# A change to a kernel

A Trainium2 kernel in raw Bass. Each change is traced through the code before it is run; then its result is given, and at the end why.

## The inputs

From the reference program:

~~~python
D_MODEL = 1024
BATCH = 1
SEQ = 1024
DEPTH = 1
CTX_LEN = 256
GRID_W = 64
ROPE_THETA = 10000.0
NORM_EPS = 1e-6
Q_BLOCK = 128
A_HEADS = 4
A_HEAD_DIM = 64
A_WIDTH = A_HEADS * 2 * A_HEAD_DIM
B_HEADS = 8
B_NOPE = 64
B_ROPE = 32
B_VDIM = 64
B_Q_RANK = 256
B_KV_RANK = 128
B_WIDTH = B_HEADS * B_VDIM
MIX_WIDTH = A_WIDTH + B_WIDTH
IN_WIDTH = 3 * A_WIDTH + B_Q_RANK + B_KV_RANK + B_ROPE
SPLIT_POINTS = (A_WIDTH, 2 * A_WIDTH, 3 * A_WIDTH, 3 * A_WIDTH + B_Q_RANK,
                3 * A_WIDTH + B_Q_RANK + B_KV_RANK)
FFN_HIDDEN = -(-8 * D_MODEL // (3 * 256)) * 256
HEAD_DIM = 128
DN_HEADS = D_MODEL // 256
DN_WIDTH = DN_HEADS * HEAD_DIM
CONV_WIDTH = 4
CHUNK = 64
SWA_GROUPS = ((128, 1), (512, 4), (2048, 16))
N_GROUPS = 3
SWA_HEADS = D_MODEL // 256
SWA_WIDTH = SWA_HEADS * HEAD_DIM
ROPE_DIM = HEAD_DIM // 4
ROPE_THETA_2 = 500000.0
N_BRANCHES = 2
EPS = 1e-6
NEG_INF = -1e30
IN_COLS = sum(IN_SIZES)
_drawn_inputs = setup_inputs
def setup_inputs(seed=0):
    out = dict(first_inputs(seed))
    for name, value in second_inputs(seed + 1).items():
        if name != "x":
            out[name + "_2"] = value
    return out
def setup_inputs(seed=0):
    import zlib
    import numpy as np
    out = dict(_drawn_inputs(seed))
    spreads = {}
    factors = {'b_ada': 4.157,
     'q_a_norm': 8.0,
     'kv_a_norm': 8.0,
     'w_q_up': 2.717,
     'diff_lambda': 4.982,
     'diff_subln': 5.815,
     'norm_w_2': 5.251,
     'dn_dt_bias_2': 8.0,
     'dn_norm_w_2': 8.0,
     'q_norm_w_2': 8.0,
     'k_norm_w_2': 8.0}
    for name, (base, spread) in spreads.items():
        noise = np.random.default_rng([zlib.crc32(name.encode()), seed]).standard_normal(out[name].shape)
        drawn = base * np.exp(spread * noise) if base else spread * noise
        out[name] = __import__('jax').numpy.asarray(drawn.astype(out[name].dtype))
    for name, factor in factors.items():
        out[name] = (out[name] * factor).astype(out[name].dtype)
    return out
~~~

## The kernel

This version passes the check below. Parts that the changes do not touch are left out, as marked.

~~~python
import math
from contextlib import ExitStack
import numpy as np
import concourse.bass as bass
from concourse import mybir
F32 = mybir.dt.float32
F32R = mybir.dt.float32r
ALU = mybir.AluOpType
ACT = mybir.ActivationFunctionType
AX_X = mybir.AxisListType.X
ds = bass.ds
P = 128
D = 1024
KT = D // P
LAT, CTX = 1024, 256
TOK = LAT + CTX
NQ = LAT // P
NKEY = TOK // P
BANK = 512
# ... lines 20 to 26 left out
SCALE_A = 64.0 ** -0.5
SCALE_B = 96.0 ** -0.5
SCALE_S = 128.0 ** -0.5
DN = 4
GROUPS = ((128, 1), (512, 4), (2048, 16))
PAD = 8
LEVELS = 7
# ... lines 34 to 38 left out
ROW_AT = {}
for _name, _n in ROWS:
    ROW_AT[_name] = sum(n for _, n in ROWS[:len(ROW_AT)])
# ... lines 42 to 64 left out
    for lv in range(1, LEVELS):
# ... lines 66 to 100 left out
        for kt in range(max(0, n + 1 - SPAN[g]), n + 1):
# ... lines 102 to 108 left out
def build(nc, t):
    ctx = ExitStack()
    sem = lambda name: ctx.enter_context(nc.semaphore(name))
# ... lines 112 to 120 left out
    level = [consts[:, 6 + n, :] for n in range(LEVELS)]
    pcol = at("pcol", 7808, 144)
# ... lines 123 to 158 left out
    pt = at("pt", A0 + 26112, TOK)
# ... lines 160 to 176 left out
    pt_b = at("pt_b", A0 + 27648, TOK)
    st_b = at("st_b", A0 + 29600, 2, 4)
    qs_b = at("qs_b", A0 + 29696, LAT)
    v_b = at("v_b", A0 + 30720, NKEY, 512)
# ... lines 181 to 203 left out
    qkv = at("qkv", A0, 12, LAT)
# ... lines 205 to 207 left out
    dn = at("dn", A0 + 40400, DN, LAT)
    heads = lambda name, n: at(name, A0 + n, DN, P)
    st_qkv = at("st_qkv", A0 + 12288, 12, P)
    eg, dc, db, u_t, a_t = (heads(n, 13824 + 512 * j) for j, n in enumerate(("eg", "dc", "db", "u_t", "a_t")))
    kbg, ktail, vbeta, qg = (heads(n, 16384 + 512 * j) for j, n in enumerate(("kbg", "ktail", "vbeta", "qg")))
    tt, tm, ym, u_s, w_t, v_new, state, o_n, gx, s_dec = (heads(n, 34816 + 512 * j) for j, n in enumerate(
# ... lines 214 to 223 left out
    g_c, e_gc, beta_eg, tail, o_ss = (at(n, A0 + 40328 + 8 * j, 4) for j, n in enumerate(("g_c", "e_gc", "beta_eg", "tail", "o_ss")))
# ... lines 225 to 250 left out
    ps = ctx.enter_context(nc.psum_tensor("ps", [P, 8 * BANK], F32))
    bank = lambda b, n=BANK: ps[:, b * BANK:b * BANK + n]
    x_scratch = nc.dram_tensor("x_scratch", [P, KT, LAT], F32, kind="Internal").ap()
    FREE = 1
# ... lines 255 to 288 left out
    dve_did, dve_link, dve_enter, dve_leave = chain(nc.vector, dve_step)
    act_did, act_link, act_enter, act_leave = chain(nc.scalar, act_step)
# ... lines 291 to 293 left out
    def norm(x, nk, pieces, u, rs, gain, shift, hi, lo, out=None):
        before, before_split = norm_pieces
# ... lines 296 to 299 left out
        def norm_act(act):
            for p, (o, n, which) in enumerate(pieces):
# ... lines 302 to 307 left out
                nc.scalar.activation(rs[:, 0:n], rs[:, 0:n], ACT.Exp, scale=-0.5).then_inc(norm_rooted, 1)
# ... lines 309 to 320 left out
        def norm_dve(dve):
            for p, (o, n, which) in enumerate(pieces):
# ... lines 323 to 337 left out
                nc.vector.tensor_tensor(view(lo, o, n), u[:, 0:nk, 0:n],
                                        view(hi, o, n).bitcast(F32), ALU.subtract).then_inc(norm_finished, 1)
        return norm_act, norm_pe, norm_dve, before
    eps_col = at("eps_col", 8600, 1)
# ... lines 342 to 354 left out
    def gemm(pe, m, s, hi, lo, pieces, first=None):
        pe.wait_ge(w_split[s], m + 1)
        for k in range(KT):
            for n_pass, (w, a) in enumerate(((w_hi, hi), (w_hi, lo), (w_lo, hi))):
# ... lines 359 to 362 left out
    two = lambda b: [(b, 0, 512), (b + 1, 512, 512)]
    three = lambda b: two(b) + [(b + 2, 1024, 256)]
    tmp_full, rope_done, rot_done = pair("tmp_full"), pair("rope_done"), pair("rot_done")
    v_full, v_turned, v_kept = pair("v_full"), pair("v_turned"), pair("v_kept")
    c_kept = sem("c_kept")
    q_staged, scores_ready, maxed, e_ready = sem("q_staged"), sem("scores_ready"), sem("maxed"), sem("e_ready")
    mixed, turned, pt_dve, pt_act = sem("mixed"), sem("turned"), sem("pt_dve"), sem("pt_act")
    o_kept = sem("o_kept")
    qb_staged, b_scores, b_maxed, b_e, b_turned = sem("qb_staged"), sem("b_scores"), sem("b_maxed"), sem("b_e"), sem("b_turned")
    b_pt0, b_pt1, b_pt2, b_av, b_kept = sem("b_pt0"), sem("b_pt1"), sem("b_pt2"), sem("b_av"), sem("b_kept")
    up_in, up_hi, up_split = sem("up_in"), sem("up_hi"), sem("up_split")
    kr_rot, vb_mm, vb_kept = sem("kr_rot"), sem("vb_mm"), sem("vb_kept")
    qb_mm, qb_tmp, qb_rot, qb_done, kb_mm, kb_kept = (sem(n) for n in ("qb_mm", "qb_tmp", "qb_rot", "qb_done", "kb_mm", "kb_kept"))
    cat_scaled, cat_turned, cat_taken, cat_rounded = sem("cat_scaled"), pair("cat_turned"), pair("cat_taken"), pair("cat_rounded")
# ... lines 377 to 386 left out
    w_out2_v = t["w_out_2"].rearrange("l (k p) n -> p (l k) n", p=P)
    x_rows, ctx_rows = t["x"].rearrange("b n d -> (b n) d"), t["ctx"].rearrange("b n d -> (b n) d")
    lam_summed, lam_exp, o_mm, att_ready = sem("lam_summed"), sem("lam_exp"), sem("o_mm"), sem("att_ready")
# ... lines 390 to 397 stand in the diff
    win_in, zs_in, pt_even, pt_odd = S("win_in", "zs_in", "pt_even", "pt_odd")
    split_hi = sem("split_hi")
    xp_in, y_stored = pair("xp_in"), pair("y_stored")
    A_TILES = A_HEADS * NQ
    y_mm, y_masked, z_mm, tt_new, t_new, uw_mm, uw_kept, ws_mm, v_new_ready = (
        scores_ready, maxed, e_ready, mixed, turned, pt_dve, pt_act, o_mm, o_kept)
    B_TILES = B_HEADS * NQ
    s_mm, s_masked, s_exp, so_mm, so_kept, so_scaled, so_turned, s_turned = (
        b_scores, b_maxed, b_e, b_av, b_kept, b_pt0, b_pt1, b_pt2)
    qk_in, qk_mm, qk_rooted, qk_done, vs_in, vs_turned, vs_done = (
        qb_mm, qb_rot, qb_tmp, qb_done, kb_mm, kb_kept, qb_staged)
# ... lines 409 to 421 left out
    zeroed, w_rounded, wd_rounded = sem("zeroed"), pair("w_rounded"), pair("wd_rounded")
    block = ctx.enter_context(nc.Block())
    @block.sync
    def _(sp):
# ... lines 426 to 434 left out
        for name, n in ROWS:
# ... lines 436 to 438 left out
            sp.dma_start(param_rows[ROW_AT[name]:ROW_AT[name] + n, 0, :], src).then_inc(params_in, 16)
        sp.dma_start(param_rows[0:48, 1, :], t["conv_w_2"].rearrange("l j o (f n) -> (l j o f) n", n=P)).then_inc(params_in, 16)
        sp.dma_start(lam_in[:, :, :, :].rearrange("p a b n -> p (a b n)"),
                     t["diff_lambda"].rearrange("l a n -> l (a n)").broadcast_to([P, 256])).then_inc(small_in, 16)
        sp.dma_start(alog[:, :], t["dn_a_log_2"].broadcast_to([P, 4])).then_inc(small_in, 16)
        sp.dma_start(dtb[:, :], t["dn_dt_bias_2"].broadcast_to([P, 4])).then_inc(small_in, 16)
# ... lines 445 to 538 left out
    def _(pool):
# ... lines 540 to 544 left out
        def split_chunk(m, s, raw, hi, lo, loaded, used, rounded, split):
            flat = lambda w: w[:, s, :, :].rearrange("p k n -> p (k n)")
# ... lines 547 to 570 left out
    def _(act):
        act.wait_ge(lam_summed, 1)
        nc.scalar.activation(lam_e[:, :], lam_e[:, :], ACT.Exp).then_inc(lam_exp, 1)
        act.wait_ge(params_turned, 2)
        nc.scalar.activation(pcol[:, 0:N_ROWS], bank(6, N_ROWS), ACT.Copy)
        nc.scalar.activation(pcol[:, CONV_AT:CONV_AT + 48], bank(7, 48), ACT.Copy).then_inc(pcol_ready, 1)
        act.wait_ge(pcol_ready, 1)
        nc.scalar.activation(silu_c[:, :, :].rearrange("p k w -> p w k"),
                             pcol[:, 48:64].rearrange("p (w k) -> p w k", w=2), ACT.Silu).then_inc(silu_ready, 1)
        with act.Fori(0, 5) as i:
            for s in range(2):
                act.wait_ge(x_turned[s], i + 1)
                nc.scalar.activation(xt5[:, 0:4, ds(i * 256 + s * P, P)],
                                     bank(2 * s).rearrange("p (k n) -> p k n", k=4), ACT.Copy).then_inc(xt_act[s], 1)
# ... lines 585 to 588 left out
        for m, keys, n0 in ((M_Q, False, 0), (M_K, True, 2)):
            with act.Fori(0, 2) as i:
                for s in range(2):
                    act.wait_ge(w_done[s], i + m + 1)
                    act.wait_ge(rope_done[s], i + n0 + FREE)
                    if keys:
                        nc.scalar.activation(k_a[:, ds(i * 2 + s, 1), LAT:TOK], bank(3 * s + 2, CTX).rearrange("p (k n) -> p k n", k=1), ACT.Copy)
                    nc.scalar.activation(rope_tmp[:, s, :], bank(3 * s, LAT), ACT.Copy).then_inc(tmp_full[s], 1)
        meet(act, "proj_q")
        with act.Fori(0, 2) as i:
            for s in range(2):
                act.wait_ge(w_done[s], i + M_V + 1)
                nc.scalar.activation(v_tmp[:, s, :], bank(3 * s, TOK), ACT.Copy).then_inc(v_full[s], 1)
        meet(act, "proj_v")
        for s in range(2):
            act.wait_ge(w_done[s], M_C + 1)
            nc.scalar.activation(cq[:, s, :], bank(3 * s, LAT), ACT.Copy).then_inc(c_kept, 1)
        for s, dst in enumerate((ckv[:, :], kr[0:BD, :])):
            act.wait_ge(w_done[s], M_C + 2)
            nc.scalar.activation(dst, ps[0:BD if s else P, 3 * s * BANK:3 * s * BANK + TOK], ACT.Copy)
        meet(act, "proj_c")
        def square_output(h, qt):
            act.wait_ge(o_kept, h * NQ + qt + 1 + FREE)
            nc.scalar.activation(sq_junk[:, qt % 2, :], att[:, qt, ds(h * P, P)], ACT.Square, accum_out=st_a[:, ds(h * NQ + qt, 1)])
# ... lines 613 to 619 stand in the diff
                act.wait_ge(maxed, h * NQ + qt + 1)
                for w in range(2):
                    last = nc.scalar.activation(e_a[:, qt % 2, w, :], ps[:, w * TOK:(w + 1) * TOK], ACT.Exp,
                                                bias=st_m[:, qt % 2, w:w + 1], scale=SCALE_A,
                                                accum_out=st_s[:, qt % 2, w:w + 1])
                last.then_inc(e_ready, 1)
# ... lines 626 to 637 left out
        nc.scalar.activation(kvup_hi[:, :], kvup_raw[:, :], ACT.Copy).then_inc(up_hi, 1)
        meet(act, "prep_b")
        for g in range(2):
            for h in range(4):
# ... lines 642 to 645 left out
                nc.scalar.activation(tmp_b[0:BD, h % 2, :], ps[0:BD, 0:LAT], ACT.Copy).then_inc(qb_tmp, 1)
                act.wait_ge(kb_mm, n + 1)
                nc.scalar.activation(k_b[0:NOPE, h, :], ps[0:NOPE, 4 * BANK:4 * BANK + TOK], ACT.Copy).then_inc(kb_kept, 1)
            meet(act, f"heads_b{g}")
            with act.Fori(0, 4) as h:
                act.wait_ge(b_kept, h * NQ + g * 32 + FREE)
# ... lines 652 to 659 stand in the diff
                    if qt:
                        take_transposes(qt - 1)
                    act.wait_ge(b_maxed, n + 1)
                    nc.scalar.activation(e_b[:, qt % 2, :], bank(b, TOK), ACT.Exp, bias=st_b[:, qt % 2, 0:1],
                                         scale=SCALE_B, accum_out=st_b[:, qt % 2, 1:2]).then_inc(b_e, 1)
                take_transposes(NQ - 1)
            meet(act, f"attn_b{g}")
        act_link(nc.scalar.activation(st_a[:, :], st_a[:, :], ACT.Ln, bias=eps_col[:, 0:1], scale=1.0 / P))
        nc.scalar.activation(st_a[:, :], st_a[:, :], ACT.Exp, scale=-0.5).then_inc(cat_scaled, 1)
        for f in range(KT):
            s = f % 2
            act.wait_ge(cat_taken[s], f // 2 + 1)
            nc.scalar.activation(cat_hi[:, f, :], cat_t[:, s, :], ACT.Copy).then_inc(cat_rounded[s], 1)
# ... lines 673 to 676 left out
        def gate_and_round(i):
# ... lines 678 to 681 left out
            for s in range(2):
                act.wait_ge(wd_done[1], i)
                act.wait_ge(up_mixed[s], i + 1)
                nc.scalar.activation(hid_hi[:, s, :], hid[:, s, :], ACT.Copy).then_inc(hid_rounded[s], 1)
# ... lines 686 to 694 left out
        with act.Fori(0, 6) as i:
            for s in range(2):
                act.wait_ge(w_done[s], i + M_DN + 1)
                act.wait_ge(conv_done[s], i + CAT_PAIRS)
                nc.scalar.activation(conv_in[:, s, PAD:PAD + LAT], bank(2 * s, LAT), ACT.Copy).then_inc(conv_full[s], 1)
# ... lines 700 to 709 left out
        nc.scalar.activation(w_ba_hi[:, :, :], w_ba[:, :, :], ACT.Copy).then_inc(ba_hi, 1)
        meet(act, "dn_proj")
        with act.Fori(0, 4) as i:
# ... lines 713 to 717 left out
            for s in range(2):
                act.wait_ge(d_summed[s], i + 1 + V_PAIRS)
                act_link(nc.scalar.activation(rs_d[:, s, :], bank(2 * s, LAT), ACT.Ln, bias=eps_col[:, 0:1], scale=float(P)))
                nc.scalar.activation(rs_d[:, s, :], rs_d[:, s, :], ACT.Exp, scale=-0.5).then_inc(d_rooted[s], 1)
            act_leave(2, 4)
        act.wait_ge(ba_kept, 1)
        nc.scalar.activation(beta[:, :, :], gb[:, :, 0:4], ACT.Exp, scale=-1.0)
        nc.scalar.activation(ealog[:, :], alog[:, :], ACT.Exp)
        act.wait_ge(g_abs, 1)
        nc.scalar.activation(g_e[:, :, :], g_e[:, :, :], ACT.Exp, scale=-1.0).then_inc(gb_exp, 1)
        act.wait_ge(g_one, 1)
# ... lines 729 to 756 stand in the diff
            def root(j):
                act.wait_ge(qk_mm, h * 6 + j + 1 + B_HEADS)
                act.wait_ge(qk_done, h * 6 + j + B_HEADS)
                act_link(nc.scalar.activation(rs_s[:, :], bank(4, LAT), ACT.Ln, bias=eps_col[:, 0:1]))
                nc.scalar.activation(rs_s[:, :], rs_s[:, :], ACT.Exp, scale=-0.5).then_inc(qk_rooted, 1)
            act.wait_ge(so_kept, h * NQ + B_TILES + FREE)
            for c in range(10):
                s = c % 2
                act.wait_ge(w_done[s], h * 5 + M_SWA + c // 2 + 1)
                if c < 6:
                    if c >= 2:
                        act.wait_ge(qk_done, h * 6 + c - 1 + B_HEADS)
                    norm_w = ROW_AT["q_norm_w_2"] + c
                    nc.scalar.activation(tmp_s[:, s, :], bank(2 * s, LAT), ACT.Copy, scale=pcol[:, norm_w:norm_w + 1])
                    nc.scalar.activation(sq_s[:, s, :], bank(2 * s, LAT), ACT.Square).then_inc(qk_in, 1)
                elif c < 9:
# ... lines 773 to 776 left out
                    nc.scalar.activation(tmp_s[:, s, :], bank(2 * s, LAT), ACT.Copy).then_inc(vs_in, 1)
# ... lines 778 to 782 left out
            for n in range(NQ):
# ... lines 784 to 786 left out
                nc.scalar.activation(s_m[:, s, 0:width], s_m[:, s, 0:width], ACT.Exp, bias=st_w[:, s, 4:5],
                                     accum_out=st_w[:, s, 5:6]).then_inc(s_exp, 1)
                for b in range(1, BATCHES[n], 2):
                    act.wait_ge(s_turned, h * ALL_BATCHES + sum(BATCHES[:n]) + b + 1 + B_TILES)
                    w = min(BANK, width - b * BANK)
                    nc.scalar.activation(pt_s[:, 1, 0:w], bank(5, w), ACT.Copy).then_inc(pt_odd, 1)
# ... lines 793 to 800 left out
        nc.scalar.activation(dn_hi[:, :, :], dn[:, :, :], ACT.Copy).then_inc(split_hi, 1)
        nc.scalar.activation(sw_hi[:, :, :], sw[:, :, :], ACT.Copy).then_inc(split_hi, 1)
# ... lines 803 to 810 left out
        with act.Fori(0, 4) as i:
            for s in range(2):
                act.wait_ge(y_turned[s], i + 1 + DOWNS)
                act.wait_ge(y_stored[s], i * 16 + FREE)
# ... lines 815 to 818 left out
        for s in range(2):
            act.wait_ge(y_stored[s], 64 + FREE)
    @block.vector
    def _(dve):
# ... lines 823 to 856 left out
        with dve.Fori(0, 2) as i:
            for s in range(2):
                dve.wait_ge(v_turned[s], i + 1)
                nc.vector.tensor_copy(v_a[:, :, ds(i * 256 + s * P, P)],
                                      bank(3 * s, TOK).rearrange("p (t n) -> p t n", n=P)).then_inc(v_kept[s], 1)
        meet(dve, "proj_v")
        dve.wait_ge(lam_exp, 1)
        nc.vector.scalar_tensor_tensor(minus_lam[:, :], lam_e[:, 1:2], -LAM_INIT, lam_e[:, 0:1], ALU.add, ALU.subtract)
# ... lines 865 to 867 left out
        with dve.Fori(0, A_HEADS) as h:
            dve_enter(h, 3 * NQ)
            dve.wait_ge(o_mm, h * NQ + FREE)
            for w in range(2):
# ... lines 872 to 881 stand in the diff
                                        None, ALU.mult).then_inc(o_kept, 1)
            for qt in range(NQ):
                s, n = qt % 2, h * NQ + qt
# ... lines 885 to 892 stand in the diff
                nc.vector.scalar_tensor_tensor(prob[:, s, :], e_a[:, s, 1, :], st_c[:, s, :], e_a[:, s, 0, :],
# ... lines 894 to 900 stand in the diff
        add_ada_bias(16, 48, ps[:, 7 * BANK + 384:7 * BANK + 448])
        dve.wait_ge(up_in, 64)
        norm_cq_dve(dve)
        norm_kv_dve(dve)
        dve.wait_ge(up_hi, 1)
        nc.vector.tensor_tensor(qup_lo[:, :, :], qup_raw[:, :, :], qup_hi[:, :, :].bitcast(F32), ALU.subtract)
        nc.vector.tensor_tensor(kvup_lo[:, :], kvup_raw[:, :], kvup_hi[:, :].bitcast(F32), ALU.subtract).then_inc(up_split, 1)
# ... lines 908 to 912 left out
        for kt in range(NKEY):
            dve.wait_ge(vb_mm, kt + 1)
            nc.vector.tensor_copy(v_b[:, kt, :], bank(kt % 2)).then_inc(vb_kept, 1)
        meet(dve, "prep_b")
        for g in range(2):
            for h in range(4):
# ... lines 919 to 922 left out
                dve.wait_ge(qb_rot, n + 1)
                dve_link(nc.vector.tensor_tensor(tmp_b[0:BD, h % 2, :], ps[0:BD, 2 * BANK:4 * BANK], sin_b[0:BD, :], ALU.mult))
                nc.vector.tensor_tensor(q_b[0:BD, h, :], q_b[0:BD, h, :], tmp_b[0:BD, h % 2, :], ALU.add).then_inc(qb_done, 1)
# ... lines 926 to 939 stand in the diff
                    nc.vector.tensor_scalar(att[:, qt, ds(h * 64 + 512 + g * 256, 64)], ps[:, t0:t0 + 64], st_b[:, s, 3:4], None, ALU.mult)\
                        .then_inc(b_kept, 1)
                for qt in range(NQ):
                    s, n = qt % 2, h * NQ + g * 32 + qt
                    dve.wait_ge(b_scores, n + 1)
# ... lines 945 to 953 stand in the diff
        dve.wait_ge(cat_scaled, 1)
        for qt in range(NQ):
            a = att[:, qt, 0:512].rearrange("p (h n) -> p h n", h=A_HEADS)
            last = nc.vector.tensor_tensor(a, a, st_a[:, :].rearrange("p (h q w) -> p h q w", q=NQ, w=1)[:, :, qt, :]
                                           .broadcast_to([P, A_HEADS, P]), ALU.mult)
# ... lines 959 to 1026 left out
        nc.vector.tensor_tensor(w_ba_lo[:, :, :], w_ba[:, :, :], w_ba_hi[:, :, :].bitcast(F32), ALU.subtract).then_inc(ba_split, 1)
# ... lines 1028 to 1030 left out
        for f0, scale in ((0, SCALE_S), (2, 1.0)):
            with dve.Fori(0, 2) as i:
                for s in range(2):
                    dve.wait_ge(d_rooted[s], i + f0 + 1 + V_PAIRS + FREE)
                    x = qkv[:, ds(i * 2 + 2 * f0 + s, 1), :].rearrange("p k n -> p (k n)")
                    nc.vector.scalar_tensor_tensor(x, x, scale, rs_d[:, s, :], ALU.mult, ALU.mult).then_inc(d_scaled[s], 1)
        per_head = lambda a: a[:, :].rearrange("p (c n) -> p c n", c=1).broadcast_to([P, 8, 4])
# ... lines 1038 to 1046 left out
        nc.vector.scalar_tensor_tensor(g_log[:, :, :], g_x[:, :, :], -1.0, per_head(ealog), ALU.mult, ALU.mult)
        nc.vector.memset(state[:, :, :], 0.0)
        meet(dve, "dn_l2")
        flat = lambda a: a[:, :, :].rearrange("p h n -> p (h n)")
        over_heads = lambda m: m.rearrange("p (h n) -> p h n", h=1).broadcast_to([P, DN, P])
# ... lines 1052 to 1059 stand in the diff
            dve.wait_ge(gc_mm, c + 1)
            dve_link(nc.vector.tensor_copy(g_c[:, :], bank(2, 4)))
# ... lines 1062 to 1067 stand in the diff
            dve_link(tt_(flat(db), bank(1), flat(dc), ALU.mult))
            dve.wait_ge(kk_mm, c + 1)
# ... lines 1070 to 1102 stand in the diff
            dve_enter(h, 6 * 3 + NQ * 3)
            def rotate(j):
                dst, s = (q_s if j < 3 else k_s)[:, j % 3, :], j % 2
# ... lines 1106 to 1116 left out
            def take_output(n):
                s, m = n % 2, h * NQ + n
                dve.wait_ge(s_exp, m + 1 + B_TILES + FREE)
# ... lines 1120 to 1175 left out
    def _(pe):
        def turn(dst, src, n=P):
            return nc.tensor.transpose(dst, src, ident[0:n, 0:n])
# ... lines 1179 to 1207 left out
        for m, pieces, n0 in ((M_Q, two, 0), (M_K, three, 2)):
            with pe.Fori(0, 2) as i:
                for s in range(2):
                    pe.wait_ge(rope_done[s], i + n0 + FREE)
# ... lines 1212 to 1218 left out
        with pe.Fori(0, 2) as i:
            for s in range(2):
                pe.wait_ge(v_kept[s], i + FREE)
# ... lines 1222 to 1234 left out
        with pe.Fori(0, A_HEADS) as h:
            def scores(qt):
                pe.wait_ge(e_ready, h * NQ + qt + FREE)
                for w in range(2):
                    o = 0
                    while o < TOK:
                        c = w * TOK + o
                        n = min(TOK - o, BANK - c % BANK)
                        last = nc.tensor.matmul(ps[:, c:c + n], qs[:, w, qt * P:(qt + 1) * P], k_a[:, ds(h, 1), o:o + n],
                                                start=True, stop=True)
                        o += n
                last.then_inc(scores_ready, 1)
            def attend(qt):
                n = h * NQ + qt
                pe.wait_ge(mixed, n + 1)
                pe.wait_ge(o_kept, n + FREE)
# ... lines 1251 to 1257 stand in the diff
                    last = nc.tensor.matmul(ps[:, ds(h * 16 + 7 * BANK + 384 + qt * 2, 2)], ada_w2[:, qt % 2, k, :],
                                            silu_c[:, k, :], start=k == 0, stop=k == KT - 1)
                last.then_inc(ada_used[qt % 2], 1)
                for kt in range(NKEY):
                    last = nc.tensor.matmul(ps[:, 7 * BANK + 256:7 * BANK + 384], pt[:, kt * P:(kt + 1) * P],
                                            v_a[:, kt, ds(h * P, P)], start=kt == 0, stop=kt == NKEY - 1)
                last.then_inc(o_mm, 1)
# ... lines 1265 to 1281 left out
        for kt in range(NKEY):
            if kt >= 2:
                pe.wait_ge(vb_kept, kt - 1)
# ... lines 1285 to 1288 left out
        for g in range(2):
# ... lines 1290 to 1315 left out
            with pe.Fori(0, 4) as h:
                def scores_b(qt):
                    pe.wait_ge(b_e, h * NQ + g * 32 + max(qt - 1, 0) + FREE)
                    for b, o in enumerate(range(0, TOK, BANK)):
                        n = min(BANK, TOK - o)
                        if b == 2:
                            pe.wait_ge(b_kept, h * NQ + g * 32 + max(qt - 1, 0) + FREE)
                        last = nc.tensor.matmul(bank(3 * (qt % 2) + b, n), qs_b[0:BD, qt * P:(qt + 1) * P],
                                                k_b[0:BD, ds(h, 1), o:o + n], start=True, stop=True)
                    last.then_inc(b_scores, 1)
                def attend_b(qt):
                    n = h * NQ + g * 32 + qt
                    own = (2 + 3 * (qt % 2)) * BANK
                    pe.wait_ge(b_e, n + 1 + FREE)
                    for t0, k0, k1 in ((6 * BANK, 0, 4), (7 * BANK, 4, 8), (own + 256, 8, 10)):
                        for kt in range(k0, k1):
# ... lines 1332 to 1342 stand in the diff
                for qt in range(1, NQ):
                    scores_b(qt)
                    attend_b(qt - 1)
# ... lines 1346 to 1355 left out
        with pe.Fori(0, 4) as i:
            for s in range(2):
                pe.wait_ge(added[s], i + FREE)
# ... lines 1359 to 1409 left out
        for qt in range(NQ):
# ... lines 1411 to 1416 left out
        with pe.Fori(0, 4) as i:
            for s in range(2):
                pe.wait_ge(d_squared[s], i + 1 + V_PAIRS)
                pe.wait_ge(d_rooted[s], i + V_PAIRS + FREE)
                for b in range(2):
# ... lines 1422 to 1435 stand in the diff
            pe.wait_ge(staged, c + 1)
# ... lines 1437 to 1470 stand in the diff
                nc.tensor.matmul(bank(6)[:, h * P:(h + 1) * P], qg[:, h, :], state[:, h, :], start=True, stop=False)
# ... lines 1472 to 1481 stand in the diff
                s = c % 2
                if c < 6:
# ... lines 1484 to 1497 left out
            pe.wait_ge(so_kept, h * NQ + B_TILES + FREE)
# ... lines 1499 to 1512 left out
            def attend(n):
                m, tiles = h * NQ + n, window_tiles(n)
                pe.wait_ge(s_exp, m + 1 + B_TILES + FREE)
                pe.wait_ge(so_kept, m + B_TILES + FREE)
# ... lines 1517 to 1521 left out
                def weigh_batch(b):
# ... lines 1523 to 1528 left out
                    for j in range(4 * b, min(4 * b + 4, len(tiles))):
                        g, kt, _ = tiles[j]
# ... lines 1531 to 1539 left out
                turn(bank(7, P), on_s[:, n % 2, :]).then_inc(so_turned, 1)
# ... lines 1541 to 1591 left out
~~~

## The check

Each version is built for the chip and then run in the instruction-level simulator with its race detector on. The run must end, and the outputs must be finite and agree with the reference within bounds. A version can fail by a data race, a semaphore race, a deadlock, NaN or inf, wrong values, a read of memory that it has not written, or a refusal by the build. The simulator fills memory that was never written with NaN and refuses most reads of bytes that still belong to an earlier tile. The race detector takes semaphore waits and drains, with what follows from them, as order. Queue order serves between TensorE's matmuls and transposes, except in the row-tile case below; on another engine it does not order a compute instruction's write after an earlier compute instruction's read, whatever the distance. It also counts as data races, when nothing orders them, two engines on one PSUM bank and 32-partition quadrant, reads included; two matmuls from different row tiles of one tiling mode into one bank and quadrant; and two Pool instructions in which different Q7 cores both read or both write the same 16 partitions, the cores being counted from each operand's start partition. A wait on an engine's compute instruction covers its earlier compute instructions. Most reads of SBUF or PSUM bytes last written under another tensor's name are refused, padding included.

## Change 1, to the kernel above

~~~diff
--- before.py
+++ after.py
@@ -390,8 +390,8 @@
     S = lambda *names: [sem(n) for n in names]
     spilled2, ba_in, ba_mm, ba_hi, ba_split, gb_exp = S("spilled2", "ba_in", "ba_mm", "ba_hi", "ba_split", "gb_exp")
     ba_kept, g_abs, g_one = S("ba_kept", "g_abs", "g_one")
-    staged, g_staged, gc_mm, gx_ready, eg_ready, e_done, kk_mm, kv_turned = S(
-        "staged", "g_staged", "gc_mm", "gx_ready", "eg_ready", "e_done", "kk_mm", "kv_turned")
+    staged, g_staged, gc_mm, gx_ready, e_done, kk_mm, kv_turned = S(
+        "staged", "g_staged", "gc_mm", "gx_ready", "e_done", "kk_mm", "kv_turned")
     tt_first, t_turned, t_kept, ops_ready = S("tt_first", "t_turned", "t_kept", "ops_ready")
     od_mm, state_mm, state_new = S("od_mm", "state_mm", "state_new")
     od_rooted, on_ready, on_turned, dn_kept = S("od_rooted", "on_ready", "on_turned", "dn_kept")
@@ -613,7 +613,7 @@
         with act.Fori(0, A_HEADS) as h:
             def take_transposes(qt):
                 act.wait_ge(turned, h * NQ + qt + 1)
-                nc.scalar.activation(pt[:, 512:1024], bank(6), ACT.Copy).then_inc(pt_act, 1)
+                nc.scalar.activation(pt[:, :], ps[:, 5 * BANK:5 * BANK + TOK], ACT.Copy).then_inc(pt_act, 1)
             for qt in range(NQ):
                 if qt:
                     take_transposes(qt - 1)
@@ -652,8 +652,10 @@
                 nc.scalar.activation(qs_b[0:BD, :], q_b[0:BD, ds(h, 1), :].rearrange("p k n -> p (k n)"), ACT.Copy)\
                     .then_inc(qb_staged, 1)
                 def take_transposes(qt):
-                    act.wait_ge(b_turned, h * 24 + g * 96 + qt * 3 + 1)
-                    nc.scalar.activation(pt_b[:, 0:512], bank(6), ACT.Copy).then_inc(b_pt0, 1)
+                    for j, (k0, k1, t0) in enumerate(((0, 512, 6 * BANK), (512, 1024, 7 * BANK),
+                                                      (1024, 1280, (2 + 3 * (qt % 2)) * BANK + 256))):
+                        act.wait_ge(b_turned, h * 24 + g * 96 + qt * 3 + j + 1)
+                        nc.scalar.activation(pt_b[:, k0:k1], ps[:, t0:t0 + k1 - k0], ACT.Copy).then_inc((b_pt0, b_pt1, b_pt2)[j], 1)
                 for qt in range(NQ):
                     n = h * NQ + g * 32 + qt
                     b = 3 * (qt % 2)
@@ -729,28 +731,35 @@
         nc.scalar.activation(g_e[:, :, :], g_e[:, :, :], ACT.Ln).then_inc(gb_exp, 1)
         meet(act, "dn_l2")
         flat = lambda a: a[:, :, :].rearrange("p h n -> p (h n)")
-        with act.Fori(0, NQ) as c:
-            act_enter(c, 2)
+        def root_output(c):
+            act.wait_ge(od_mm, c)
+            for h in range(DN):
+                last = nc.scalar.activation(u_s[:, h, :], bank(6)[:, h * P:(h + 1) * P], ACT.Square, accum_out=o_ss[:, h:h + 1])
+            act_link(last)
+            act_link(nc.scalar.activation(o_ss[:, :], o_ss[:, :], ACT.Ln, bias=eps_col[:, 0:1], scale=1.0 / P))
+            nc.scalar.activation(o_ss[:, :], o_ss[:, :], ACT.Exp, scale=-0.5).then_inc(od_rooted, 1)
+        def delta_chunk(c, first):
             act.wait_ge(kv_turned, c + FREE)
             act.wait_ge(ops_ready, c + FREE)
             nc.scalar.activation(st_qkv[:, :, :], qkv[:, :, ds(c * P, P)], ACT.Copy).then_inc(staged, 1)
+            if not first:
+                root_output(c)
             act.wait_ge(gx_ready, c + 1)
             nc.scalar.activation(flat(eg), bank(0), ACT.Exp)
             nc.scalar.activation(e_gc[:, :], g_c[:, :], ACT.Exp)
-            nc.scalar.activation(tail[:, :], tail[:, :], ACT.Exp).then_inc(eg_ready, 1)
+            nc.scalar.activation(tail[:, :], tail[:, :], ACT.Exp)
             nc.scalar.activation(flat(dc), flat(gx), ACT.Exp).then_inc(e_done, 1)
             act.wait_ge(t_turned, c + 1)
             nc.scalar.activation(flat(tm), bank(7), ACT.Copy).then_inc(t_kept, 1)
             act.wait_ge(uw_mm, c + 1 + A_TILES)
             nc.scalar.activation(flat(u_s), bank(3), ACT.Copy)
             nc.scalar.activation(flat(w_t), bank(4), ACT.Copy).then_inc(uw_kept, 1)
-            act.wait_ge(od_mm, c + 1)
-            for h in range(DN):
-                last = nc.scalar.activation(u_s[:, h, :], bank(6)[:, h * P:(h + 1) * P], ACT.Square, accum_out=o_ss[:, h:h + 1])
-            act_link(last)
-            act_link(nc.scalar.activation(o_ss[:, :], o_ss[:, :], ACT.Ln, bias=eps_col[:, 0:1], scale=1.0 / P))
-            nc.scalar.activation(o_ss[:, :], o_ss[:, :], ACT.Exp, scale=-0.5).then_inc(od_rooted, 1)
-            act_leave(2, NQ)
+        delta_chunk(0, True)
+        with act.Fori(1, NQ) as c:
+            act_enter(c - 1, 2)
+            delta_chunk(c, False)
+            act_leave(2, NQ - 1)
+        root_output(NQ)
         meet(act, "delta")
         with act.Fori(0, DN) as h:
             act_enter(h, 6)
@@ -872,10 +881,6 @@
                 a, b = 64 * w, 64 * w + 64
                 last = nc.vector.tensor_copy(qs[a:b, w, :], q_a[a:b, ds(h, 1), :].rearrange("p k n -> p (k n)"))
             last.then_inc(q_staged, 1)
-            def take_transposes(qt):
-                dve.wait_ge(turned, h * NQ + qt + 1)
-                nc.vector.tensor_copy(pt[:, 0:512], bank(5))
-                nc.vector.tensor_copy(pt[:, 1024:1280], bank(7, 256)).then_inc(pt_dve, 1)
             def take_output(qt):
                 dve.wait_ge(o_mm, h * NQ + qt + 1 + FREE)
                 nc.vector.tensor_scalar(att[:, qt, ds(h * P, P)], ps[:, 7 * BANK + 256:7 * BANK + 384], st_r[:, qt % 2, 0:1],
@@ -885,8 +890,6 @@
                 dve.wait_ge(scores_ready, n + 1)
                 dve_link(nc.vector.tensor_reduce(st_x[:, s, :], ps[:, 0:2 * TOK].rearrange("p (w n) -> p w n", w=2), AX_X, ALU.max))
                 nc.vector.tensor_scalar(st_m[:, s, :], st_x[:, s, :], -SCALE_A, None, ALU.mult).then_inc(maxed, 1)
-                if qt:
-                    take_transposes(qt - 1)
                 dve.wait_ge(e_ready, n + 1 + FREE)
                 dve_link(nc.vector.reciprocal(st_r[:, s, :], st_s[:, s, :]))
                 dve_link(nc.vector.tensor_scalar(st_c[:, s, :], st_r[:, s, 1:2], st_s[:, s, 0:1], minus_lam[:, 0:1], ALU.mult, ALU.mult))
@@ -894,7 +897,6 @@
                                                ALU.mult, ALU.add).then_inc(mixed, 1)
                 if qt:
                     take_output(qt - 1)
-            take_transposes(NQ - 1)
             take_output(NQ - 1)
             dve_leave(3 * NQ, A_HEADS)
         meet(dve, "attn_a")
@@ -926,14 +928,9 @@
             meet(dve, f"heads_b{g}")
             with dve.Fori(0, 4) as h:
                 dve_enter(h, 2 * NQ)
-                def take_transposes(qt):
-                    dve.wait_ge(b_turned, h * 24 + g * 96 + qt * 3 + 2)
-                    nc.vector.tensor_copy(pt_b[:, 512:1024], bank(7)).then_inc(b_pt1, 1)
-                    dve.wait_ge(b_turned, h * 24 + g * 96 + qt * 3 + 3)
-                    t0 = (2 + 3 * (qt % 2)) * BANK + 256
-                    nc.vector.tensor_copy(pt_b[:, 1024:1280], ps[:, t0:t0 + 256]).then_inc(b_pt2, 1)
                 def take_output(qt):
                     s = qt % 2
+                    dve.wait_ge(b_e, h * NQ + g * 32 + qt + 1 + FREE)
                     dve_link(nc.vector.reciprocal(st_b[:, s, 3:4], st_b[:, s, 1:2]))
                     dve.wait_ge(b_av, h * NQ + g * 32 + qt + 1)
                     t0 = (2 + 3 * s) * BANK
@@ -945,9 +942,7 @@
                     dve_link(nc.vector.tensor_reduce(st_b[:, s, 2:3], bank(3 * s, TOK), AX_X, ALU.max))
                     nc.vector.tensor_scalar(st_b[:, s, 0:1], st_b[:, s, 2:3], -SCALE_B, None, ALU.mult).then_inc(b_maxed, 1)
                     if qt:
-                        take_transposes(qt - 1)
                         take_output(qt - 1)
-                take_transposes(NQ - 1)
                 take_output(NQ - 1)
                 dve_leave(2 * NQ, 4)
             meet(dve, f"attn_b{g}")
@@ -1052,8 +1047,15 @@
         over_cols = lambda a: a.rearrange("p (h n) -> p h n", n=1).broadcast_to([P, DN, P])
         in_heads = lambda b: bank(b).rearrange("p (h n) -> p h n", h=DN)
         tt_ = nc.vector.tensor_tensor
-        with dve.Fori(0, NQ) as c:
-            dve_enter(c, 8)
+        def normalise_output(c):
+            dve.wait_ge(od_rooted, c)
+            tt_(o_n[:, :, :], in_heads(6), over_cols(o_ss[:, :]), ALU.mult).then_inc(on_ready, 1)
+        def gate_output(c):
+            dve.wait_ge(on_turned, c)
+            z = dn[:, :, ds(c * P - P, P)]
+            norm_w = pcol[:, ROW_AT["dn_norm_w_2"]:ROW_AT["dn_norm_w_2"] + 1]
+            nc.vector.scalar_tensor_tensor(z, in_heads(7), norm_w, z, ALU.mult, ALU.mult).then_inc(dn_kept, 1)
+        def delta_chunk(c, first):
             dve.wait_ge(kv_turned, c + FREE)
             nc.vector.tensor_copy(g_st[:, 0:4], g_log[:, ds(c, 1), :].rearrange("p c n -> p (c n)"))
             nc.vector.tensor_copy(g_st[:, 4:8], beta[:, ds(c, 1), :].rearrange("p c n -> p (c n)")).then_inc(g_staged, 1)
@@ -1062,6 +1064,8 @@
             dve_did(tt_(tail[:, :], in_heads(0)[:, :, P - 1], g_c[:, :], ALU.subtract))
             dve_link(tt_(gx[:, :, :], over_cols(g_c[:, :]), in_heads(0), ALU.subtract))
             nc.vector.tensor_scalar(flat(gx), flat(gx), 0.0, -1.0, ALU.max, ALU.mult).then_inc(gx_ready, 1)
+            if not first:
+                normalise_output(c)
             dve.wait_ge(e_done, c + 1)
             dve_link(tt_(dc[:, :, :], dc[:, :, :], over_heads(tri), ALU.mult))
             dve_did(tt_(beta_eg[:, :], g_st[:, 4:8], e_gc[:, :], ALU.mult))
@@ -1070,33 +1074,40 @@
             dve_link(tt_(flat(u_t), bank(3), flat(db), ALU.mult))
             dve_link(tt_(ym[:, :, :], u_t[:, :, :], over_heads(level[0]), ALU.mult))
             tt_(tt[:, :, :], over_heads(ident), ym[:, :, :], ALU.subtract).then_inc(tt_first, 1)
+            if not first:
+                gate_output(c)
             tt_(flat(a_t), bank(4), flat(dc), ALU.mult)
             dve.wait_ge(kv_turned, c + 1 + FREE)
             tt_(kbg[:, :, :], in_heads(5), over_cols(beta_eg[:, :]), ALU.mult)
             tt_(ktail[:, :, :], in_heads(5), over_cols(tail[:, :]), ALU.mult)
             tt_(vbeta[:, :, :], in_heads(6), over_cols(g_st[:, 4:8]), ALU.mult)
             tt_(qg[:, :, :], st_qkv[:, 0:4, :], eg[:, :, :], ALU.mult).then_inc(ops_ready, 1)
+            tt_(s_dec[:, :, :], state[:, :, :], over_cols(eg[:, :, P - 1]), ALU.mult)
             for lv in range(1, LEVELS):
-                n = c * (LEVELS - 1) + lv
-                dve.wait_ge(y_mm, n + A_TILES)
-                tt_(ym[:, :, :], in_heads(0), over_heads(level[lv]), ALU.mult).then_inc(y_masked, 1)
-                dve.wait_ge(z_mm, n + A_TILES + FREE)
-                tt_(flat(tt), flat(tt), bank(1), ALU.subtract).then_inc(tt_new, 1)
-                if lv < LEVELS - 1:
-                    tt_(flat(tm), flat(tm), bank(2), ALU.subtract).then_inc(t_new, 1)
-            tt_(s_dec[:, :, :], state[:, :, :], over_cols(eg[:, :, P - 1]), ALU.mult)
+                n = c * 2 * (LEVELS - 1) + 2 * (lv - 1)
+                two_heads = lambda a, g: a[:, 2 * g:2 * g + 2, :]
+                product = lambda b, g: bank(b)[:, 2 * g * P:(2 * g + 2) * P].rearrange("p (h n) -> p h n", h=2)
+                for g in range(2):
+                    dve.wait_ge(y_mm, n + g + 1 + A_TILES)
+                    tt_(two_heads(ym, g), product(3 * g, g), level[lv].rearrange("p (h n) -> p h n", h=1).broadcast_to([P, 2, P]),
+                        ALU.mult).then_inc(y_masked, 1)
+                for g in range(2):
+                    dve.wait_ge(z_mm, n + g + 1 + A_TILES + FREE)
+                    if lv < LEVELS - 1:
+                        tt_(two_heads(tm, g), two_heads(tm, g), product(3 * g + 2, g), ALU.subtract).then_inc(t_new, 1)
+                    tt_(two_heads(tt, g), two_heads(tt, g), product(3 * g + 1, g), ALU.subtract).then_inc(tt_new, 1)
             dve.wait_ge(uw_kept, c + 1 + A_TILES)
             dve.wait_ge(ws_mm, c + 1 + A_TILES + FREE)
             tt_(flat(v_new), flat(u_s), bank(5), ALU.subtract).then_inc(v_new_ready, 1)
             dve.wait_ge(state_mm, c + 1)
             tt_(flat(state), flat(s_dec), bank(7), ALU.add).then_inc(state_new, 1)
-            dve.wait_ge(od_rooted, c + 1)
-            tt_(o_n[:, :, :], in_heads(6), over_cols(o_ss[:, :]), ALU.mult).then_inc(on_ready, 1)
-            dve.wait_ge(on_turned, c + 1)
-            z = dn[:, :, ds(c * P, P)]
-            norm_w = pcol[:, ROW_AT["dn_norm_w_2"]:ROW_AT["dn_norm_w_2"] + 1]
-            nc.vector.scalar_tensor_tensor(z, in_heads(5), norm_w, z, ALU.mult, ALU.mult).then_inc(dn_kept, 1)
-            dve_leave(8, NQ)
+        delta_chunk(0, True)
+        with dve.Fori(1, NQ) as c:
+            dve_enter(c - 1, 8)
+            delta_chunk(c, False)
+            dve_leave(8, NQ - 1)
+        normalise_output(NQ)
+        gate_output(NQ)
         meet(dve, "delta")
         dve.wait_ge(win_in, 48)
         with dve.Fori(0, DN) as h:
@@ -1251,7 +1262,6 @@
                 for kt in range(NKEY):
                     last = turn(ps[:, 5 * BANK + kt * P:5 * BANK + (kt + 1) * P], prob[:, qt % 2, kt * P:(kt + 1) * P])
                 last.then_inc(turned, 1)
-                pe.wait_ge(pt_dve, n + 1)
                 pe.wait_ge(pt_act, n + 1)
                 pe.wait_ge(ada_in[qt % 2], h * 64 + (qt // 2 + 3) * 16)
                 for k in range(KT):
@@ -1332,11 +1342,11 @@
                             last = turn(ps[:, t0 + (kt - k0) * P:t0 + (kt - k0 + 1) * P],
                                         e_b[:, qt % 2, kt * P:(kt + 1) * P])
                         last.then_inc(b_turned, 1)
-                    for kt in (8, 9, *range(8)):
+                    for kt in range(NKEY):
                         if kt % 4 == 0:
                             pe.wait_ge((b_pt0, b_pt1, b_pt2)[kt // 4], n + 1)
                         last = nc.tensor.matmul(ps[:, own:own + 64], pt_b[:, kt * P:(kt + 1) * P],
-                                                v_b[:, kt, ds(h * 64 + g * 256, 64)], start=kt == 8, stop=kt == 7)
+                                                v_b[:, kt, ds(h * 64 + g * 256, 64)], start=kt == 0, stop=kt == NKEY - 1)
                     last.then_inc(b_av, 1)
                 pe.wait_ge(qb_staged, h + g * 4 + 1)
                 scores_b(0)
@@ -1422,14 +1432,20 @@
                     last = nc.tensor.matmul(bank(2 * s + b), ones_mean, sq_d[:, s, b * BANK:(b + 1) * BANK], start=True, stop=True)
                 last.then_inc(d_summed[s], 1)
         meet(pe, "dn_l2")
-        def per_head(b, lhs, rhs, start=True, stop=True):
+        def per_head(b, lhs, rhs, which=range(DN)):
+            for h in which:
+                last = nc.tensor.matmul(bank(b)[:, h * P:(h + 1) * P], lhs(h), rhs(h), start=True, stop=True)
+            return last
+        pairs = (range(0, 2), range(2, 4))
+        of = lambda a: lambda h: a[:, h, :]
+        def turn_output(c):
+            pe.wait_ge(on_ready, c)
+            pe.wait_ge(state_new, c + FREE)
             for h in range(DN):
-                last = nc.tensor.matmul(bank(b)[:, h * P:(h + 1) * P], lhs(h), rhs(h), start=start, stop=stop)
-            return last
-        of = lambda a: lambda h: a[:, h, :]
-        with pe.Fori(0, NQ) as c:
+                last = turn(bank(7)[:, h * P:(h + 1) * P], o_n[:, h, :])
+            last.then_inc(on_turned, 1)
+        def delta_chunk(c, first):
             pe.wait_ge(g_staged, c + 1)
-            pe.wait_ge(y_masked, c * (LEVELS - 1) + A_TILES)
             per_head(0, lambda h: g_st[:, h:h + 1].broadcast_to([P, P]), lambda h: tri)
             per_head(1, lambda h: g_st[:, 4 + h:5 + h].broadcast_to([P, P]), lambda h: ident)
             nc.tensor.matmul(bank(2, 4), tri, g_st[:, 0:4], start=True, stop=True).then_inc(gc_mm, 1)
@@ -1437,34 +1453,35 @@
             key = lambda h: st_qkv[:, 4 + h, :]
             per_head(3, key, key)
             per_head(4, key, lambda h: st_qkv[:, h, :]).then_inc(kk_mm, 1)
-            pe.wait_ge(dn_kept, c + FREE)
+            if not first:
+                turn_output(c)
             for b, g in ((5, 4), (6, 8)):
                 for h in range(DN):
                     last = turn(bank(b)[:, h * P:(h + 1) * P], st_qkv[:, g + h, :])
             last.then_inc(kv_turned, 1)
             pe.wait_ge(tt_first, c + 1)
-            pe.wait_ge(state_new, c + FREE)
+            pe.wait_ge(dn_kept, c + FREE)
             for h in range(DN):
                 last = turn(bank(7)[:, h * P:(h + 1) * P], tt[:, h, :])
             last.then_inc(t_turned, 1)
+            pe.wait_ge(t_kept, c + 1)
+            pe.wait_ge(ops_ready, c + 1 + FREE)
             for lv in range(1, LEVELS):
-                n = c * (LEVELS - 1) + lv
-                if lv == 1:
-                    pe.wait_ge(t_kept, c + 1)
-                else:
-                    pe.wait_ge(t_new, c * (LEVELS - 2) + lv - 1 + A_TILES)
-                if lv == 1:
-                    pe.wait_ge(ops_ready, c + 1 + FREE)
-                per_head(0, of(u_t), of(tm)).then_inc(y_mm, 1)
-                pe.wait_ge(y_masked, n + A_TILES)
-                last = per_head(1, of(ym), of(tt))
-                if lv < LEVELS - 1:
-                    last = per_head(2, of(tt), of(ym))
-                last.then_inc(z_mm, 1)
-            pe.wait_ge(tt_new, c * (LEVELS - 1) + LEVELS - 1 + A_TILES)
+                for g in range(2):
+                    if lv > 1:
+                        pe.wait_ge(t_new, c * 2 * (LEVELS - 2) + 2 * (lv - 2) + g + 1 + A_TILES)
+                    per_head(3 * g, of(u_t), of(tm), pairs[g]).then_inc(y_mm, 1)
+                for g in range(2):
+                    pe.wait_ge(y_masked, c * 2 * (LEVELS - 1) + 2 * (lv - 1) + g + 1 + A_TILES)
+                    last = per_head(3 * g + 1, of(ym), of(tt), pairs[g])
+                    if lv < LEVELS - 1:
+                        last = per_head(3 * g + 2, of(tt), of(ym), pairs[g])
+                    last.then_inc(z_mm, 1)
+            pe.wait_ge(tt_new, c * 2 * (LEVELS - 1) + 2 * (LEVELS - 1) + A_TILES)
             per_head(3, of(tt), of(vbeta))
             per_head(4, of(kbg), of(tt)).then_inc(uw_mm, 1)
             pe.wait_ge(uw_kept, c + 1 + A_TILES)
+            pe.wait_ge(state_new, c + FREE)
             per_head(5, of(w_t), of(state)).then_inc(ws_mm, 1)
             pe.wait_ge(v_new_ready, c + 1 + A_TILES + FREE)
             for h in range(DN):
@@ -1472,10 +1489,10 @@
                 last = nc.tensor.matmul(bank(6)[:, h * P:(h + 1) * P], a_t[:, h, :], v_new[:, h, :], start=False, stop=True)
             last.then_inc(od_mm, 1)
             per_head(7, of(ktail), of(v_new)).then_inc(state_mm, 1)
-            pe.wait_ge(on_ready, c + 1)
-            for h in range(DN):
-                last = turn(bank(5)[:, h * P:(h + 1) * P], o_n[:, h, :])
-            last.then_inc(on_turned, 1)
+        delta_chunk(0, True)
+        with pe.Fori(1, NQ) as c:
+            delta_chunk(c, False)
+        turn_output(NQ)
         meet(pe, "delta")
         with pe.Fori(0, DN) as h:
             def after(c):
~~~

### Trace

1. The diff, in order.
 - Semaphores: `eg_ready` is dropped.
 - ACT, attention A: one copy of `ps[:, 5*BANK:5*BANK+TOK]` (banks 5, 6 and half of 7) to `pt` replaces a copy of bank 6.
 - ACT, attention B: `take_transposes` makes three copies, incrementing `b_pt0`, `b_pt1`, `b_pt2`.
 - ACT, delta: `root_output` is moved one chunk later; the loop is peeled into `delta_chunk(0, True)` plus `Fori(1, NQ)`.
 - DVE, attention A: both `pt` copies and the `pt_dve` increment go.
 - DVE, attention B: both `pt_b` copies go; a `b_e` wait is added in `take_output`.
 - DVE, delta: normalise and gate are moved one chunk later; the level loop is split into two head pairs; `s_dec` is moved up.
 - PE, attention A: the `pt_dve` wait goes.
 - PE, attention B: matmul order changes from `(8, 9, *range(8))` to `range(NKEY)`.
 - PE, delta: pairs over banks 0-2 and 3-5; output transposes move to bank 7.

2. Attention A, PSUM. Does the wide ACT copy of banks 5-7 meet another engine there? For tile n, PE transposes into banks 5-7, then `last.then_inc(turned, 1)`, and ACT waits `turned >= n+1`. PE then waits `pt_act >= n+1` before the ada matmuls and the `o_mm` matmuls in bank 7. DVE reads bank 7 columns 256:384 only after `o_mm`. The next transposes wait `pe.wait_ge(o_kept, n + FREE)`, which covers `take_output` of the previous tile. Scores end at column 2560, thus banks 0-4. No overlap is left, and `pt` is TOK = 1280 wide, equal to the source.

3. Attention A, removed waits. DVE used to wait on `turned` in each trip. Does the write of `st_r[:, s, :]` at tile qt still follow the read in `take_output(qt-2)`, which queue order alone does not ensure? DVE waits `e_ready` for qt. ACT runs `take_transposes(qt - 1)` before that Exp, which waits `turned` for qt-1, and PE waited `o_kept` of qt-2 before those transposes. The chain orders it. `prob[:, s, :]` at qt was read by transposes of qt-2; DVE's `take_output(qt-2)` waited on `o_mm`, later on PE. This closes too. For liveness at qt=1: ACT needs `turned` 1, PE needs `mixed` 1 and `o_kept` at FREE, both from earlier work. No cycle.

4. Attention B, buffers and statistics. ACT writes `pt_b` after `b_turned`, which follows PE's earlier matmuls that read it. `st_b[:, s, 1:2]` is read by the reciprocal after the new wait on `b_e` n+1+FREE. Its next ACT write at qt+2 waits `b_maxed` of qt+2, issued by DVE after `take_output(qt)`; with DVE's `b_maxed` increment covering earlier instructions, that is ordered. The `b_turned` thresholds 1, 2, 3 for tile 0 match the three increments per tile; 24 per head and 96 per g agree with 8 tiles times 3.

5. Attention B, the accumulation bank. Tile qt=0, g=0, h=0: `own = (2 + 3*0)*BANK`, bank 2. The third transpose group goes to `own + 256`, columns 256:512 of bank 2, and PE increments `b_turned` to 3. ACT then runs:
 - j=0: bank 6 to `pt_b[:, 0:512]`, `b_pt0` = 1;
 - j=1: bank 7 to `pt_b[:, 512:1024]`, `b_pt1` = 1;
 - j=2: `ps[:, 2*BANK+256 : 2*BANK+512]` to `pt_b[:, 1024:1280]`, `b_pt2` = 1.

 PE now runs `for kt in range(NKEY)`. At kt=0 it waits `(b_pt0, b_pt1, b_pt2)[0] >= 1` only, then writes `ps[:, own:own + 64]`: bank 2, all 128 partitions. Does anything hold that write until ACT has read columns 256:512 of bank 2? `b_pt0` covers ACT's copy j=0 and its predecessors, not j=2, which is issued later. The matmuls kt=0..3 wait on nothing further; kt=4..7 wait on `b_pt1`, still before j=2. Only kt=8 waits on `b_pt2`. Eight writes into bank 2 are thus unordered with an ACT read of bank 2.

 In the former order kt=8 came first, so `b_pt2` was awaited before the first write to the bank. The Trainium skill on PSUM states that TensorE writing while ScalarE accesses the same bank and quadrant raises a collision even on disjoint columns, and asks for guarding by bank and quadrant rather than by address. The check counts this as a data race. Tile 1 repeats it in bank 5, and so on to tile 7. This is a finding.

6. Delta, reused counts. `uw_mm` is the name `pt_dve`, `uw_kept` is `pt_act`. The old DVE copies raised `pt_dve` 32 times, which is the A_TILES term. The diff removes that increment, and the remaining printed one is `per_head(4, of(kbg), of(tt)).then_inc(uw_mm, 1)`. ACT still has `act.wait_ge(uw_mm, c + 1 + A_TILES)`: at c=0 it needs 33 and the printed code reaches 1. PE then waits on `uw_kept`, which ACT never raises. By the printed lines this hangs at chunk 0. Some lines between the two phases are left out, so an unseen increment cannot be excluded. `pt_act` still rises 32 times, so `uw_kept` keeps its offset.

7. Delta, remaining places. Level counts: `y_mm` rises 12 per chunk and DVE waits c*12 + 2(lv-1) + g + 1, in agreement. `t_new` rises 10 per chunk over lv 1-5, and PE waits c*10 + 2(lv-2) + g + 1, in agreement. `tt_new` ends a chunk at 12. Pair 0 uses banks 0, 1, 2 and pair 1 banks 3, 4, 5. Bank 3's reader (`u_t`) and the readers of banks 4-6 are covered by `ops_ready`. Dropping `eg_ready` leaves `tail` and `eg` covered by `e_done`, a later ACT increment.

8. Ranking. Attention B runs before the delta stage, separated by `meet` points. The race of step 5 has no ordering path on any schedule and occurs in the first tile of g=0; the hang of step 6 lies far later, and a raw kernel meets it only when the run reaches it. The forecast is a data race: PE's early matmuls into the `own` bank against ACT's third copy out of it.

Verdict before the run: it fails with a data race (chance of passing: 3 in 100).

### Result

The version failed with a data race.

~~~text
PsumBankConflict: PSUM bank conflict (core 0): PE WRITE(ps) and the earlier Activation READ(ps) both use PSUM bank 2, partitions 0-31, and nothing orders them: the earlier instruction is Activation instruction #209 and engine PE is only synchronized with Activation instructions through #207.
Prior Instruction I-1239 : ACT Activation wait:S[b_turned]>=R[Activation_tmp_1236] out=[dt.float32@pt_b_107_set+1024:[[1280, 128], [1, 256]]] in=[dt.float32@ps_set+1280:[[4096, 128], [1, 256]], 0, 1, 0] func=ActivationFunctionType.Copy  update:S[b_pt2]++1
Current Instruction I-5987 :  PE Matmult out=[dt.float32@ps_set+1024:[[4096, 128], [1, 64]]] in=[dt.float32@v_b_110_set:R[PE_tmp_5985][[5120, 128], [1, 64]], dt.float32@pt_b_107_set:[[1280, 128], [1, 128]]] start_tensor_calc=True stop_tensor_calc=False tile_size=(128, 128) tile_position=(0, 0) 
~~~

## Trying a fix

Step 5 found this: PE's 64-column write at `ps` 1024 meets Activation #209, the `b_pt2` copy from 1280, in bank 2; PE is synchronized only through #207. PE must await `b_pt2` before kt=0, keeping the new order. Step 6's orphaned `A_TILES` offset on `uw_mm` goes too.

~~~diff
--- before.py
+++ after.py
@@ -752,5 +752,5 @@
             act.wait_ge(t_turned, c + 1)
             nc.scalar.activation(flat(tm), bank(7), ACT.Copy).then_inc(t_kept, 1)
-            act.wait_ge(uw_mm, c + 1 + A_TILES)
+            act.wait_ge(uw_mm, c + 1)
             nc.scalar.activation(flat(u_s), bank(3), ACT.Copy)
             nc.scalar.activation(flat(w_t), bank(4), ACT.Copy).then_inc(uw_kept, 1)
@@ -1343,4 +1343,5 @@
                                         e_b[:, qt % 2, kt * P:(kt + 1) * P])
                         last.then_inc(b_turned, 1)
+                    pe.wait_ge(b_pt2, n + 1)
                     for kt in range(NKEY):
                         if kt % 4 == 0:
~~~

`b_pt2` rises on the last of ACT's three copies, so every write into the `own` bank follows it, and the transposes it needs precede the wait on PE: no cycle. `uw_mm` now starts at 0 and rises once per chunk, which `c + 1` matches, likely with no raise in left-out lines. The risk is a further fault in the peeled delta stage or its chain counts; the printed counts there agree. Chance of passing: 83 in 100.

The patched version passed the check.

The run confirms that both edits together pass; neither was tested alone, and the patched version was not run on a chip. The `b_pt2` wait cures the collision, giving up the overlap of kt=0 to 7 with the third copy. The in-loop waits become redundant. The forecast's "every write into the `own` bank follows it" is false: the score matmuls and tail transposes precede it. Its `uw_mm` count guessed at left-out lines.

## Why change 1 failed

The deciding rule is in the Trainium skill's page on PSUM and in the check: a TensorE write and a ScalarE read may not share a bank and quadrant unordered, disjoint columns included. Before the change DVE took the slice, but the order `(8, 9, *range(8))` put the `b_pt2` wait before the first write. By that page a chip is exposed too, since kt=4 to 7 start once bank 7 is copied, as the bank 2 read starts; colliding reads return wrong data. Not run on a chip.

For the second edit, the offset in a wait on a reused semaphore must count only the increments that earlier phases still make.

The trace in hindsight. Step 5 decided it, naming the bank, the eight writes (kt=0 to 7) and the `b_pt0` wait that ends before the third copy.

Loosely worded: step 6, "`uw_kept`, which ACT never raises", true only of the delta stage. `uw_kept` is `pt_act`, raised 32 times in attention A, as the step later says; at c=0 it stalls at 32, short of 33.

That step's second fault stands on the printed lines: `uw_mm` needs 33 and reaches 1. The hang itself was not run. The patched version waits for `c + 1` and passed. A left-out raise of `uw_mm` before the delta stage would have let ACT's wait through early, beside PE's writes to bank 3, so the clean run speaks against one. The run settles the other closed doubts for the simulator only.

To carry over. When a change reorders TensorE writes into a PSUM bank and 32-partition quadrant that another engine still reads, check that the wait before the first write covers that read, even if the columns are disjoint. When it removes an increment, recount every later wait on that semaphore, under its other names too.
